# A change to a kernel

A Trainium2 kernel in raw Bass. Each change is traced through the code before it is run; then its result is given, and at the end why.

## The inputs

From the reference program:

~~~python
D_MODEL = 1024
BATCH = 1
SEQ = 512
DEPTH = 2
DEC_BATCH = 8
DEC_SEQ = 1
PAST_LEN = 2048
PAGE_SIZE = 128
N_META = 16
N_HEADS = 8
HEAD_DIM = 64
N_KV_HEADS = 4
GROUP = N_HEADS // N_KV_HEADS
ROT_DIM = HEAD_DIM // 4
ROPE_THETA = 500000.0
ATT_W = N_HEADS * HEAD_DIM
KV_W = N_KV_HEADS * HEAD_DIM
N_IDX_HEADS = 8
IDX_DIM = 64
IDX_ROT_DIM = IDX_DIM // 4
IDX_W_SCALE = (N_IDX_HEADS * IDX_DIM) ** -0.5
TOPK_MAX = 256
QBLOCK = 128
N_REC_HEADS = 4
REC_KEY_DIM = 128
REC_VAL_DIM = 128
REC_W = N_REC_HEADS * REC_KEY_DIM
REC_V = N_REC_HEADS * REC_VAL_DIM
REC_CHUNK = 64
D_FF = -(-8 * D_MODEL // (3 * 256)) * 256
EPS = 1e-6
SPLIT_SIZES = (ATT_W, KV_W, KV_W, N_IDX_HEADS * IDX_DIM, IDX_DIM, N_IDX_HEADS,
               REC_W, REC_W, REC_V, REC_V, D_MODEL, D_MODEL)
D_IN = sum(SPLIT_SIZES)
kernel_name = "meta_dsa_hgrn2_gated_hybrid_step"
_drawn_inputs = setup_inputs
def setup_inputs(seed: int = 0) -> dict:
    key = jax.random.key(seed)
    ks = jax.random.split(key, 24)
    f32 = jnp.float32
    n_pages = PAST_LEN // PAGE_SIZE
    n_pool = (DEC_BATCH * n_pages * 5) // 4
    def nrm(k, shape, scale):
        return jax.random.normal(k, shape, f32) * scale
    def gain(k, shape):
        return 1.0 + 0.01 * jax.random.normal(k, shape, f32)
    page_table = jax.random.permutation(ks[7], n_pool)[:DEC_BATCH * n_pages].reshape(DEC_BATCH, n_pages).astype(jnp.int32)
    return {
        "x_prompt": nrm(ks[0], (BATCH, SEQ, D_MODEL), 1.0),
        "x_sample": nrm(ks[1], (DEC_BATCH, DEC_SEQ, D_MODEL), 1.0),
        "cache_k": nrm(ks[2], (DEPTH, n_pool, PAGE_SIZE, N_KV_HEADS, HEAD_DIM), 1.0),
        "cache_v": nrm(ks[3], (DEPTH, n_pool, PAGE_SIZE, N_KV_HEADS, HEAD_DIM), 1.0),
        "cache_idx_k": nrm(ks[4], (DEPTH, n_pool, PAGE_SIZE, IDX_DIM), 1.0),
        "state_rec": nrm(ks[5], (DEPTH, DEC_BATCH, N_REC_HEADS, REC_KEY_DIM, REC_VAL_DIM), 0.5),
        "page_table": page_table,
        "meta_tokens": nrm(ks[6], (N_META, D_MODEL), 1.0),
        "w_in": nrm(ks[8], (DEPTH, D_MODEL, D_IN), D_MODEL ** -0.5),
        "norm_mix": gain(ks[9], (DEPTH, D_MODEL)),
        "q_norm": gain(ks[10], (DEPTH, HEAD_DIM)),
        "k_norm": gain(ks[11], (DEPTH, HEAD_DIM)),
        "lb_raw": nrm(ks[12], (DEPTH, REC_W), 0.1),
        "rec_norm": gain(ks[13], (DEPTH, REC_VAL_DIM)),
        "w_pa": nrm(ks[14], (DEPTH, ATT_W, D_MODEL), ATT_W ** -0.5),
        "w_pb": nrm(ks[15], (DEPTH, REC_V, D_MODEL), REC_V ** -0.5),
        "w_o": nrm(ks[16], (DEPTH, D_MODEL, D_MODEL), D_MODEL ** -0.5),
        "norm_ffn": gain(ks[17], (DEPTH, D_MODEL)),
        "w_gu": nrm(ks[18], (DEPTH, D_MODEL, 2 * D_FF), D_MODEL ** -0.5),
        "w_down": nrm(ks[19], (DEPTH, D_FF, D_MODEL), D_FF ** -0.5),
    }
def setup_inputs(seed=0):
    import zlib
    import numpy as np
    out = dict(_drawn_inputs(seed))
    spreads = {}
    factors = {'norm_mix': 4.014, 'q_norm': 8.0, 'k_norm': 5.218, 'rec_norm': 8.0, 'norm_ffn': 4.936}
    for name, (base, spread) in spreads.items():
        noise = np.random.default_rng([zlib.crc32(name.encode()), seed]).standard_normal(out[name].shape)
        drawn = base * np.exp(spread * noise) if base else spread * noise
        out[name] = __import__('jax').numpy.asarray(drawn.astype(out[name].dtype))
    for name, factor in factors.items():
        out[name] = (out[name] * factor).astype(out[name].dtype)
    return out
~~~

## The kernel

This version passes the check below. Parts that the changes do not touch are left out, as marked.

~~~python
def constants():
    import numpy as np
    P, T, TP = 128, 536, 528
    parts, where, at = [], {}, 0
    def add(name, a):
        nonlocal at
        full = np.zeros((P, a.shape[1]), np.float32)
        full[: a.shape[0]] = a
        where[name] = (at, a.shape[0], a.shape[1])
        parts.append(full)
        at += a.shape[1]
    i = np.arange(P)
# ... lines 13 to 36 left out
    add("not_last", np.where(i[:, None] % 16 == 15, 0.0, -3.4028235e38))
    resident = at
# ... lines 39 to 54 left out
def build(nc, t, out):
# ... lines 56 to 61 left out
    P = 128
# ... lines 63 to 65 left out
    TP = NP + META
# ... lines 67 to 71 left out
    EPS, NEG, PICKED = 1e-6, -1e30, -3e38
    IDX_SCALE = (8 * 64) ** -0.5
    ATT_SCALE = 64 ** -0.5
    TILES = [(128 * j, min(128, TP - 128 * j)) for j in range(5)]
    TILES_ALL = TILES[:4] + [(512, 24)]
    WIDTH = [128, 256, 384, 512, 528]
    SC_AT = [0, 0, 256, 640, 1152]
    COUNT = 1000
    HALVES = [64, 32, 16, 8, 4, 2, 1]
    A_TILES = [12, 8, 9, 10, 11, 4, 5, 0, 1, 2, 3, 6, 7]
    UA, UB, UC, UP, UO = 0, 16, 32, 48, 64
# ... lines 83 to 85 left out
    UNITS = 148
# ... lines 87 to 96 left out
    for r in range(8):
        if r < 7:
            items.append(("key_turn", r + 1))
        items += [("key_dots", r)] + IN_ROUND.get(r, [])
# ... lines 101 to 104 left out
    BEHIND = {7: ["new_flag", ("slots", 0), ("slots", 1)], 8: [("slots", 2), ("slots", 3)], 13: [("sel_turn", 0)],
              14: [("sel_dots", 0), ("sel_turn", 1)], 15: [("sel_dots", 1), ("sel_turn", 2)],
              16: [("sel_dots", 2), ("sel_turn", 3)], 17: [("sel_dots", 3)], 18: ["sel_rows"],
              19: [("v_turn", 0)], 20: [("v_turn", 1)], 21: ["sel_probs"], 22: ["sel_pv"], 23: ["sel_swap", ("v_turn", 2)]}
    MID = {19: "sel_rows", 21: "sel_probs", 23: "sel_swap"}
    for n in sorted(BEHIND):
        items += BEHIND[n]
    BLOCKS = 17
    STEPS = 20
    rec = ["v_sample", "k_sample", ("diagonal", 0), ("diagonal", 1), ("v_turn", 3), ("v_turn", 4)]
# ... lines 115 to 121 left out
    BLK = [(0, 0), (0, 1), (0, 2), (0, 4), (0, 3)] + [(n2, j) for n2 in range(1, 4) for j in range(4)]
    PE_AHEAD = {1: [("diagonal", 0)], 2: [("diagonal", 1)], 4: [("level", 0, 0)], 6: [("level", 1, 0)],
                7: [("level", 2, 0)], 9: [("level", 3, 0), ("level_tail", 3)], 10: [("level", 4, 0), ("level_tail", 4)],
                12: [("level", 5, 0), ("level_tail", 5)], 13: [("level", 6, 0), ("level_tail", 6)]}
    PE_AMID = {3: [("v_turn", 3), ("v_turn", 4)], 4: [("level", 0, 1)],
# ... lines 127 to 136 left out
    ACT_BEHIND = {0: ["v_sample", "k_sample"], 2: [("exp", 0, 0)], 3: [("v_turn", 3), ("v_turn", 4)], 4: [("exp", 1, 1)],
# ... lines 138 to 165 left out
    with ctx:
        def sb(name, shape, dt=f32):
            return ctx.enter_context(nc.sbuf_tensor(name, shape, dt))
# ... lines 169 to 171 left out
        raw = [sb(f"raw{i}", [P, 8, P]) for i in range(4)]
# ... lines 173 to 179 left out
        eps = sb("eps", [P, 1])
# ... lines 181 to 200 left out
        flag = sb("flag", [NB, 1])
        row_base = sb("row_base", [P, 1])
        s_tok = sb("s_tok", [NB, 328])
        w_tok = sb("w_tok", [P, 5, 8])
        w_page = sb("w_page", [P, 8, 8])
        w_new = sb("w_new", [NB, 8, 8])
        swapped = sb("swapped", [P, 8, NB])
        q_idx = sb("q_idx", [P, P])
        q_sel = sb("q_sel", [P, 2, NB, 8])
        sc_page = sb("sc_page", [P, P + 1])
        new_tmp = sb("new_tmp", [NB, 64])
        sel_s = sb("sel_s", [P, 2, 64])
        sel_p = sb("sel_p", [64, 260])
        sel_c = sb("sel_c", [64, 4])
# ... lines 215 to 221 stand in the diff
        size = nc.sbuf_usable_end - base
        normed = nc.alloc_sbuf_tensor_at("normed", [P, 2, KT, T], f32r, offset=base_n)
        def place(name, shape, offset, dt=f32):
            n = 1
            for d in shape[1:]:
                n *= d
            n *= 1 if dt == u8 else 4
            assert offset + n <= size, (name, offset + n, size)
            return nc.alloc_sbuf_tensor_at(name, shape, dt, offset=base + offset)
        TB = T * 4
        A = place("proj_att", [P, 13, T], 0)
        PB0 = 29248
        B = place("proj_rec", [P, 16, T], PB0)
        idx_pages = place("idx_pages", [P, 2, 2048], PB0)
# ... lines 236 to 258 left out
        E = place("E", [P, 2, TP], o_ss)
# ... lines 260 to 273 left out
        X = [X0, X1, X2]
# ... lines 275 to 305 left out
        def C(name, rows=None):
            at, r, c = where[name]
            return cst[0:(rows or r), at:at + c]
        raw_ready = [sem(f"raw_ready{i}") for i in range(4)]
        hi_done, lo_done = sem("hi_done"), sem("lo_done")
# ... lines 311 to 315 left out
        qk_drained = [sem(f"qk_drained{i}") for i in range(2)]
        turn_filled = [sem(f"turn_filled{i}") for i in range(2)]
# ... lines 318 to 320 left out
        S = {n: sem(n) for n in (
# ... lines 322 to 325 left out
            "masks_ready setup rows_ready k_gathered0 k_gathered1 k_gathered2 k_gathered3 v_gathered exps recips probs pv_filled pv_drained keys state_cleared tail_filled tail_drained rank_filled sample_filled sample_drained mask_final mask_copied att_hi att_lo q_sel_ready "
# ... lines 327 to 332 left out
        def wait(eng, name, L, per, n):
            eng.wait_ge(S[name], L * per + n)
        def hold(eng):
            eng.sem_inc(S["held"], 1)
# ... lines 337 to 341 left out
        def wait_drained(eng, L, item):
            eng.wait_ge(drained[ITEM[item] % 2], L * (ITEMS // 2) + ITEM[item] // 2 + 2)
        def rec_full(n):
            return rec[n][0] in ("diagonal", "level")
        def rec_tile(name):
            n = REC[name]
            return work[1][:, :] if rec_full(n) else work[1][:, 512 * (n % 2):512 * (n % 2) + 512]
        def wait_rec_filled(eng, L, name):
            eng.wait_ge(rec_filled[REC[name] % 2], L * REC_ODD[REC[name] % 2] + REC[name] // 2 + 1)
            return rec_tile(name)
        def wait_rec_drained(eng, L, name):
            eng.wait_ge(rec_drained[REC[name] % 2], L * REC_ODD[REC[name] % 2] + REC[name] // 2 + 1)
        def turn_tile_of(s):
            return work[0][:, 512 * s:512 * s + 512]
        def last_turn(s):
# ... lines 357 to 362 stand in the diff
        def squared(h):
            return sq[:, h, :] if h < 2 else tmp[:, h - 2, :]
        def rank_tile(h, half):
            return work[1][:, 512 * half:512 * half + 512] if h == 3 else acc[half][:, 1, :]
        def sample_tile(h):
            return work[0][:, 512 * (h // 3) + 128:512 * (h // 3) + 136]
        class Order:
            def __init__(self, eng, s, L, per):
                self.eng, self.s, self.L, self.per, self.n = eng, s, L, per, 0
            def __call__(self, ins):
                ins.then_inc(self.s, 1)
                self.n += 1
            def settle(self):
                self.eng.wait_ge(self.s, self.L * self.per + self.n)
            def end(self, start=0):
                assert self.n == self.per, ("signals a layer", self.n, "declared", self.per)
        VEC, SCA = t["steps"]
        def wait_unit(eng, L, u):
            eng.wait_ge(unit_done, L * UNITS + u + 3)
# ... lines 382 to 389 left out
        block = ctx.enter_context(nc.Block())
        @block.sync
        def _(sync):
            sync.sem_inc(hi_done, 4)
            sync.sem_inc(lo_done, 4)
            sync.sem_inc(unit_done, 2)
            for i in range(2):
                sync.sem_inc(qk_drained[i], 1)
# ... lines 398 to 411 left out
            def load_params():
                for l in range(DEPTH):
                    for at, src, n in ((0, t["norm_mix"][l], KT), (8, t["norm_ffn"][l], KT), (18, t["rec_norm"][l], 1),
                                       (19, t["lb_raw"][l], 4)):
                        if l or at:
                            sync.dma_start(params[:, l, at:at + n], src.rearrange("(k p) -> p k", p=P),
                                           allow_slow_non_contiguous=True).then_inc(S["loads_ready"], 16)
                    for at, src in ((16, t["q_norm"][l]), (17, t["k_norm"][l])):
                        for half in range(2):
                            sync.dma_start(params[64 * half:64 * half + 64, l, at:at + 1],
# ... lines 422 to 427 left out
            for L in range(DEPTH):
                def load(u, q, slot, src, kt):
                    sync.wait_ge(hi_done, L * UNITS + u + 1)
                    sync.wait_ge(lo_done, L * UNITS + u + 1)
                    if isinstance(u, int):
                        hold(sync)
                    sync.dma_start(raw[slot][:, 0:kt, :], src).then_inc(raw_ready[slot], 16)
                def cols(w, col, lo=0, kt=KT):
                    return w[ds(L, 1), lo * P:(lo + kt) * P, ds(col, P)].rearrange("l (k p) n -> p (l k) n", p=P)
# ... lines 437 to 444 left out
                for n in range(13, 16):
                    sync.wait_ge(lo_done, L * UNITS + n + 1)
# ... lines 447 to 450 left out
                with sync.Fori(0, 4) as g:
                    for i in range(4):
                        load(UC + g * 4 + i, UC // 4 + g, i,
# ... lines 454 to 476 left out
                for dst, lo, n in ((kp, 0, 256), (vp, 256, 256), (kip, 512, 64)):
                    d = dst[ds(L, 1), 0, :, :].rearrange("l t c -> (l t) c")
                    sync.dma_start(d[0:512, :].rearrange("(j p) c -> p j c", p=P), tok[:, 0:4, lo:lo + n])\
                        .then_inc(S["tok_stored"], 16)
                    sync.dma_start(d[512:528, :], tok[0:16, 4, lo:lo + n]).then_inc(S["tok_stored"], 16)
                for dst, lo, n in ((ksm, 0, 256), (vsm, 256, 256), (kism, 512, 64)):
                    sync.dma_start(dst[ds(L, 1), :, 0, :].rearrange("l b c -> (l b) c"), tok[16:24, 4, lo:lo + n])\
                        .then_inc(S["tok_stored"], 16)
                for h in range(4):
# ... lines 486 to 489 left out
                    else:
                        sync.wait_ge(S["s0_stored"], L * 64 + 16 * (h - 1))
                        hold(sync)
                        wait(sync, "pv_filled", L, BLOCKS, 14 + h)
# ... lines 494 to 549 left out
        def _(pool):
            for L in range(DEPTH):
                def rest(u, slot, kt):
                    s = slot % 2
                    pool.wait_ge(hi_done, L * UNITS + u + 5)
                    pool.tensor_tensor(w_lo[s][:, 0:kt, :], raw[slot][:, 0:kt, :], w_hi[s][:, 0:kt, :].bitcast(f32),
                                       ALU.subtract).then_inc(lo_done, 1)
# ... lines 557 to 598 left out
                pool.wait_ge(raw_ready[1], L * (UNITS // 4 * 16) + 3 * 16 + 16)
                pool.wait_ge(raw_ready[2], L * (UNITS // 4 * 16) + 3 * 16 + 16)
                pool.wait_ge(raw_ready[3], L * (UNITS // 4 * 16) + 3 * 16 + 16)
                hold(pool)
                pool.drain().then_inc(lo_done, 3)
# ... lines 604 to 624 left out
                wait_unit(pool, L, UC + 15)
# ... lines 626 to 641 left out
        def _(pe):
            ident = C("ident")
            def transpose(dst, src):
                k = src.shape[0]
                return pe.transpose(dst, src, ident[0:k, 0:k])
# ... lines 647 to 656 left out
            for L in range(DEPTH):
# ... lines 658 to 664 left out
                def unit_part(u, s, k_at, k_end, kt, mov, k0, o, q, start=True, stop=True, fresh=None):
                    if k_at == 0:
                        pe.wait_ge(lo_done, L * UNITS + u + 5)
# ... lines 668 to 690 left out
                def rope_item(n):
# ... lines 692 to 694 left out
                    else:
                        at = A_TILES.index(n)
                        pe.wait_ge(taken[at % 2], L * (OUTS // 2) + at // 2 + 2)
# ... lines 698 to 739 left out
                def key_turn(r):
# ... lines 741 to 743 left out
                    for m in range(8):
                        lo = (r % 2) * 1024 + m * P
                        mm = transpose(ps[:, m * P:(m + 1) * P], idx_pages[:, q % 2, lo:lo + P])
# ... lines 747 to 758 left out
                for r in range(8):
# ... lines 760 to 764 left out
                    for step in IN_ROUND.get(r, ()):
# ... lines 766 to 801 left out
                for j in range(1, 5):
                    r0, n = TILES[j]
                    w = min(512, WIDTH[j])
# ... lines 805 to 834 left out
                def slots(r):
                    ps = begin(("slots", r))
                    for m in range(4):
                        half, b = r // 2, 4 * (r % 2) + m
                        at = (m // 2) * 512 + (m % 2) * 137
                        mm = pe.matmul(ps[:, at:at + 137], slot_b[:, b, half, :], lists[:, :], start=True, stop=True)
# ... lines 841 to 893 left out
                def v_turn(c):
                    r0, n = TILES[c]
                    ps = begin(("v_turn", c))
                    for h in range(4):
                        mm = transpose(ps[0:n, h * P:(h + 1) * P], B[:, 8 + h, r0:r0 + n])
                    finish(mm, ("v_turn", c))
                def sel_swap():
                    ps = begin("sel_swap")
# ... lines 902 to 904 left out
                    finish(mm, "sel_swap")
                sample_step = {"slots": slots, "sel_turn": sel_turn, "sel_dots": sel_dots, "new_flag": new_flag,
                               "v_turn": v_turn, "sel_rows": sel_rows, "sel_probs": sel_probs, "sel_swap": sel_swap}
                for n in range(24):
# ... lines 909 to 918 left out
                    for step in BEHIND.get(n, ()):
                        if step in ("sel_rows", "sel_probs", "sel_pv", "sel_swap"):
# ... lines 921 to 926 left out
                def qk(block):
                    n2, j = BLK[block]
                    r0, n = TILES[j]
                    for s in range(2):
                        pe.wait_ge(qk_drained[s], L * BLOCKS + block + 1)
                    hold(pe)
                    for c in range(0, WIDTH[j], 512):
                        w = min(512, WIDTH[j] - c)
                        for m in range(4) if j == 4 else [n2]:
                            for s in range(2):
                                p0 = 64 * s
                                key = A[p0:p0 + 64, 4 + m // 2, :] if 64 * (m % 2) == p0 else k_dup[p0:p0 + 64, m // 2, :]
                                query = A[p0:p0 + 64, m, r0:r0 + n]
                                if j == 4:
                                    query = A[p0:p0 + 64, :, :].rearrange("p a t -> p (a t)")[:, m * T + r0:m * T + r0 + 32]
                                out_rows = acc[s][32 * m:32 * m + 32, c // 512, 0:w] if j == 4 else acc[s][0:n, c // 512, 0:w]
                                mm = pe.matmul(out_rows, query, key[:, c:c + w], start=True, stop=True)
                                if c + w == WIDTH[j] and (j < 4 or m == 3):
                                    mm.then_inc(qk_filled[s], 1)
                def turn(block, s):
                    n2, j = BLK[block]
                    ps = turn_tile_of(s)
                    if L * BLOCKS + block:
                        pe.wait_ge(turn_drained[s], L * BLOCKS + block)
                        wait(pe, "pv_drained", L, BLOCKS, block)
                    wait(pe, "probs", L, 2 * BLOCKS, 2 * block + s + 1)
                    hold(pe)
# ... lines 954 to 960 stand in the diff
                    n, ps = TILES[j][1], pv_tile()
                    for s in range(2):
                        pe.wait_ge(turn_drained[s], L * BLOCKS + block + 1)
                    hold(pe)
                    for m in range(4) if j == 4 else [n2]:
                        at = m * n if j == 4 else 0
                        for c in range(j + 1):
                            w = min(P, WIDTH[j] - c * P)
                            for s in range(2):
                                right = short_turned(s)[0:w, c * 64 + at:c * 64 + at + n] if j == 4 else pT[0:w, s, c, 0:n]
                                mm = pe.matmul(ps[64 * s:64 * s + 64, at:at + n], tok[0:w, c, 256 + m * 64:320 + m * 64],
                                               right, start=c == 0, stop=c == j)
                    if block in SAMPLE_OF:
                        mm = rec_sample(SAMPLE_OF[block])
# ... lines 975 to 984 left out
                def sample_turn(name):
                    ps = rec_begin(name)
                    if name == "k_sample":
                        wait(pe, "keys", L, 4, 4)
                    src = B[:, 8:12, TP:T] if name == "v_sample" else K[:, :, TP:T]
# ... lines 990 to 992 left out
                def late_v_turn(c):
                    r0, n = TILES[c]
                    ps = rec_begin(("v_turn", c))
                    for h in range(4):
                        mm = transpose(ps[0:n, h * P:(h + 1) * P], B[:, 8 + h, r0:r0 + n])
                    rec_finish(mm, ("v_turn", c))
# ... lines 999 to 1006 left out
                def level(lev, hp):
                    ps, at = rec_begin(("level", lev, hp)), X[lev % 3]
                    wait(pe, "lev_ready", L, 14, 2 * lev + 2)
                    for m in range(8):
                        h, c = 2 * hp + m // 4, m % 4
                        mm = pe.matmul(ps[:, m * P:(m + 1) * P], at[:, h, c * P:(c + 1) * P], at[:, h, c * P:(c + 1) * P],
# ... lines 1013 to 1023 left out
                def rank1(h):
                    if h == 0:
                        wait_rec_drained(pe, L, "k_sample")
# ... lines 1027 to 1043 left out
                def late_sample(h):
                    wait(pe, "pv_drained", L, BLOCKS, BLOCKS)
# ... lines 1046 to 1053 left out
                def chunk_out(c):
# ... lines 1055 to 1058 left out
                    if c >= 3:
                        wait_rec_drained(pe, L, ("v_turn", c))
# ... lines 1061 to 1067 left out
                    ps = rec_begin(("state", c))
                    wait_rec_drained(pe, L, ("decayed", c))
                    for h in range(4):
                        mm = pe.matmul(ps[:, h * P:(h + 1) * P], decayed[0:n, c % 2, h * P:(h + 1) * P],
                                       v_tok[0:n, c, h * P:(h + 1) * P], start=True, stop=True)
                    rec_finish(mm, ("state", c))
                rec_step = {"v_turn": late_v_turn, "diagonal": diagonal, "level": level, "level_tail": level_tail,
                            "rank1": rank1, "rec_sample": late_sample, "decayed": chunk_decayed, "rec_out": chunk_out, "state": chunk_state}
                def rec_steps(steps):
                    for step in steps:
                        if isinstance(step, tuple):
                            rec_step[step[0]](*step[1:])
                        else:
                            sample_turn(step)
                pe.wait_ge(taken[0], L * (OUTS // 2) + OP // 2 + 1)
# ... lines 1083 to 1092 stand in the diff
                        hold(pe)
                        rec_steps(["v_sample", "k_sample"])
# ... lines 1095 to 1100 stand in the diff
                    rec_steps(PE_BEHIND.get(block, ()))
                wait(pe, "pv_drained", L, BLOCKS, BLOCKS)
                wait(pe, "tail_drained", L, 5, 5)
                wait(pe, "s0_ready", L, 32, 24)
                hold(pe)
                wait(pe, "att_hi", L, 4, 4)
                wait(pe, "att_lo", L, 4, 4)
                hold(pe)
                def att_unit(n):
                    unit(UP + n, n % 2, 4, att_hl, 0, n % 2, OP // 2 + n // 2)
                att_unit(0)
                late_sample(2)
                att_unit(1)
                rank1(3)
                att_unit(2)
# ... lines 1116 to 1170 left out
                if ITEM.get("none") is not None:
# ... lines 1172 to 1181 left out
        def _(act):
            def drain_x(k):
                act.wait_ge(S["x_turned"], k + 1)
                act.activation(x[:, k, :], acc[k % 2][:, :, :].rearrange("p a b -> p (a b)")[:, 0:T], ACT.Copy)\
                    .then_inc(S["x_ready"], 1)
            def split(L, u, slot, q, kt=KT):
                act.wait_ge(raw_ready[slot], L * (UNITS // 4 * 16) + q * 16 + 16)
                act.wait_ge(unit_done, L * UNITS + u + 1)
                act.activation(w_hi[slot % 2][:, 0:kt, :], raw[slot][:, 0:kt, :], ACT.Copy).then_inc(hi_done, 1)
            def gain_hi(k, gain):
                act.activation(normed[:, 0, k, :], x[:, k, :], ACT.Copy, scale=gain).then_inc(S["normed_hi"], 1)
# ... lines 1193 to 1206 left out
            for L in range(DEPTH):
                so = Order(act, S["scalar_order"], L, SCA)
                def drain_to(dst, item, func=ACT.Copy, src=None, **kw):
                    ps = wait_filled(act, L, item)
                    act.activation(dst, ps if src is None else src, func, **kw).then_inc(drained[slot_of(item)], 1)
                def root(item):
                    drain_to(halves(rnorm[:, :]), item, ACT.Sqrt, pair(work[slot_of(item)]), scale=1.0 / DM, bias=eps[:, 0:1])
# ... lines 1214 to 1224 left out
                def qk_square(m):
                    at = A_TILES.index(order[m])
                    act.wait_ge(taken[at % 2], L * (OUTS // 2) + at // 2 + 2)
# ... lines 1228 to 1230 left out
                def head_root(m):
# ... lines 1232 to 1234 left out
                    drain_to(halves(std[:, :]), ("sumsq", n), ACT.Sqrt, pair(work[slot_of(("sumsq", n))]),
                             scale=1.0 / 64, bias=eps[:, 0:1])
# ... lines 1237 to 1244 left out
                for n in range(3, 8):
                    split_front(n)
                    if L == 0 and n == 3:
                        act.wait_ge(S["masks_ready"], 2)
                        act.activation(lb_tmp[:, 2:4, :], lb_tmp[:, 0:2, :], ACT.Exp).then_inc(S["bounds_exp"], 1)
# ... lines 1250 to 1264 left out
                for r in range(8):
# ... lines 1266 to 1274 left out
                    for step in IN_ROUND.get(r, ()):
# ... lines 1276 to 1304 left out
                for j in range(1, 5):
                    n = TILES[j][1]
                    for h in range(8):
# ... lines 1308 to 1310 left out
                        w = min(512, WIDTH[j])
# ... lines 1312 to 1314 left out
                def sel_turn(r):
# ... lines 1316 to 1320 left out
                    so(act.activation(sel_turned[0], ps[:, 0:512], ACT.Copy))
                    act.activation(sel_turned[1], ps[:, 512:1024], ACT.Copy).then_inc(drained[slot_of(("sel_turn", r))], 1)
                def sel_exp():
                    wait(act, "sel_exp", L, 1, 1)
                    act.activation(sel_p[:, 0:257], sel_p[:, 0:257], ACT.Exp, bias=sel_c[:, 1:2], scale=ATT_SCALE,
                                   accum_out=sel_c[:, 2:3]).then_inc(S["sel_out"], 1)
                def behind(n):
                    for step in BEHIND.get(n, ()):
                        if step[0] == "sel_turn":
                            sel_turn(step[1])
                        if step[0] == "v_turn":
# ... lines 1332 to 1337 left out
                            wait(act, "forget", L, 4, h + 1)
                            act.activation(log_f[:, h, :], B[:, 4 + h, 0:TP], ACT.Ln).then_inc(S["log_forget"], 1)
                for n in range(7, 16):
                    rec_unit(n)
                    if n >= 8:
                        behind(n - 8)
                def spill_gate(n):
                    wait(act, "gate_acted", L, 16, n + 1)
                    hold(act)
                    act.dma_start(gate_dram[n // 2, :, n % 2, :], gate_out[:, n % 2, :])\
                        .then_inc(S[f"gate_spilled{n % 2}"], 16)
                for n in range(16):
                    split(L, UC + n + 2, (n + 2) % 4, (UC + n + 2) // 4, KT if n < 14 else 4)
                    act.wait_ge(taken[n % 2], L * (OUTS // 2) + (OC + n) // 2 + 2)
                    hold(act)
# ... lines 1353 to 1359 stand in the diff
                def rec_drain(dst, name, src=None):
                    ps = wait_rec_filled(act, L, name)
                    act.activation(dst, ps if src is None else src(ps), ACT.Copy).then_inc(rec_drained[REC[name] % 2], 1)
                def att_drain(block):
                    n2, j = BLK[block]
                    r0, n = TILES[j]
                    wait(act, "pv_filled", L, BLOCKS, block + 1)
                    if block in SAMPLE_OF:
                        act.activation(B[:, 8 + SAMPLE_OF[block], TP:T], sample_tile(SAMPLE_OF[block]), ACT.Copy)\
                            .then_inc(S["sample_drained"], 1)
                    if j == 4:
                        act.activation(A[:, 0:4, r0:r0 + n], pv_tile()[:, 0:4 * n].rearrange("p (m t) -> p m t", t=n), ACT.Copy)\
                            .then_inc(S["pv_drained"], 1)
                    else:
                        act.activation(A[:, n2, r0:r0 + n], pv_tile()[:, 0:n], ACT.Copy).then_inc(S["pv_drained"], 1)
                def late_v_drain(c):
# ... lines 1376 to 1378 left out
                    rec_drain(v_tok[0:n, c, :], ("v_turn", c), lambda ps: ps[0:n, :])
                def level_exp(lev, half):
                    hs, w = HALVES[lev], (512 if HALVES[lev] >= 16 else TP)
                    wait(act, "lev_diff", L, 14, 2 * lev + half + 1)
                    at = X[lev % 3][:, :, 0:w].rearrange("p h (b c) -> p h b c", c=2 * hs)
                    at = at[:, :, :, 0:hs] if half else at[:, :, :, hs:]
                    act.activation(at, at, ACT.Exp).then_inc(S["lev_exp"], 1)
                def last_decays():
                    wait(act, "decay_sum", L, 20, 20)
                    so(act.activation(last_decay[:, :, 0:4],
                                      B[:, 4:8, 0:512].rearrange("p h (c t) -> p h c t", t=P)[:, :, :, P - 1], ACT.Exp))
                    so(act.activation(last_decay[:, :, 4:5], B[:, 4:8, TP - 1:TP], ACT.Exp))
                def key_exp(c):
# ... lines 1392 to 1394 left out
                    for h in range(4):
                        act.activation(X1[:, h, r0:r0 + n], B[:, 4 + h, r0:r0 + n], ACT.Exp, scale=-1.0,
                                       bias=B[:, 4 + h, r0 + n - 1:r0 + n]).then_inc(S["k_exp"], 1)
                def query_exp():
                    wait_rec_filled(act, L, ("level", 5, 1))
                    wait(act, "tail_filled", L, 5, TAILS.index(5) + 1)
                    act.activation(X2[:, :, :], B[:, 4:8, 0:TP], ACT.Exp).then_inc(S["decay_last"], 1)
# ... lines 1402 to 1404 left out
                def sample_drain(h):
                    wait(act, "sample_filled", L, 2, h - 1)
                    act.activation(B[:, 8 + h, TP:T], sample_tile(h), ACT.Copy).then_inc(S["sample_drained"], 1)
# ... lines 1408 to 1411 left out
                rec_step = {"exp": level_exp, "key_exp": key_exp, "v_turn": late_v_drain, "decayed": decayed_drain,
                            "rec_out": out_drain, "rec_sample": sample_drain}
                def rec_steps(steps):
                    for step in steps:
                        if isinstance(step, tuple):
                            rec_step[step[0]](*step[1:])
                        elif step == "last_decay":
                            last_decays()
                        elif step == "query_exp":
                            query_exp()
                        elif step == "att_hi":
                            att_high()
                        else:
                            rec_drain((v_s if step == "v_sample" else k_s)[:, :], step, lambda ps: ps[0:NB, :])
                def att_high():
                    wait(act, "pv_drained", L, BLOCKS, BLOCKS)
                    wait(act, "att_ready", L, 4, 4)
                    act.wait_ge(S["tok_stored"], L * 144 + 144)
                    hold(act)
                    for n in range(4):
                        act.activation(att_hl[:, 0, n, :], A[:, n, :], ACT.Copy).then_inc(S["att_hi"], 1)
                def att_exps(block):
# ... lines 1434 to 1447 stand in the diff
                        if j < 4:
                            act.activation(pT[:, s, 0:j + 1, :], ps[:, 0:(j + 1) * P].rearrange("p (c t) -> p c t", t=P),
                                           ACT.Copy).then_inc(turn_drained[s], 1)
                        else:
                            so(act.activation(short_turned(s)[:, 0:256].rearrange("p (m t) -> p m t", t=16),
                                              ps.rearrange("p (m t) -> p m t", t=32)[:, :, 0:16], ACT.Copy))
# ... lines 1454 to 1467 stand in the diff
                def rec_square(h):
                    act.activation(squared(h), B[:, 8 + h, :], ACT.Square).then_inc(S["rec_squares"], 1)
                split_merge(2)
                sample_drain(2)
                split_merge(3)
                wait(act, "sample_drained", L, 4, 2)
                wait_rec_drained(act, L, ("rec_out", 4))
                wait_rec_drained(act, L, ("rec_out", 3))
                rec_square(0)
                rec_square(1)
                split_merge(4)
                sample_drain(3)
                wait(act, "sample_drained", L, 4, 4)
                rec_square(2)
                rec_square(3)
                split_merge(5)
                drain_to(halves(std[:, :]), "rec_sums", ACT.Sqrt, pair(work[slot_of("rec_sums")]), scale=1.0 / P,
                         bias=eps[:, 0:1])
                split_merge(6)
                for h in range(4):
                    wait(act, "rec_f", L, 4, h + 1)
                    act.activation(rec_hl[:, 0, h, :], B[:, 8 + h, :], ACT.Copy).then_inc(S["rec_hi"], 1)
# ... lines 1490 to 1495 left out
                for k in range(KT):
                    split_merge(k + 10)
                    wait(act, "mixed", L, 8, k + 1)
                    act.activation(merged[:, 0, k, :], mix[:, k % 2, :], ACT.Copy).then_inc(S["merged_hi"], 1)
# ... lines 1500 to 1508 left out
                for part in range(2):
                    with act.Fori(0, HID[part] // 2) as g:
                        for e in range(2):
# ... lines 1512 to 1517 left out
                            act.activation(hidden[:, 0, ds(g * 2 + e, 1), :].rearrange("p a t -> p (a t)"), act_f[:, :],
                                           ACT.Copy).then_inc(S["hid_hi"], 1)
# ... lines 1520 to 1530 left out
                so.end()
                act.wait_ge(S["act_done"], L * 22 + 22)
            for j, (r0, n) in enumerate(TILES_ALL):
# ... lines 1534 to 1536 left out
                else:
                    act.wait_ge(unit_done, DEPTH * UNITS + 2)
                act.activation(y_rows[0:n, j % 2, :], work[j % 2][0:n, :], ACT.Copy).then_inc(S["y_ready"], 1)
# ... lines 1540 to 1542 left out
        def _(vec):
            TT, TS, STT = vec.tensor_tensor, vec.tensor_scalar, vec.scalar_tensor_tensor
            vec.sem_inc(S["topk"], 1)
            vec.memset(eps[:, :], EPS).then_inc(S["setup"], 1)
# ... lines 1547 to 1566 left out
            for L in range(DEPTH):
# ... lines 1568 to 1574 left out
                def inverse_root(item):
                    wait_drained(vec, L, item)
                    vo(vec.reciprocal(rnorm[:, :], rnorm[:, :]))
# ... lines 1578 to 1595 left out
                def qk_norm(n):
                    wait_drained(vec, L, ("sumsq", n))
                    vo(vec.reciprocal(std[:, :], std[:, :]))
# ... lines 1599 to 1608 left out
                def prepare_bounds():
# ... lines 1610 to 1624 left out
                    vec.reciprocal(lb_tmp[:, 5, :], lb_tmp[:, 4, :]).then_inc(S["setup"], 1)
# ... lines 1626 to 1689 left out
                for r in range(8):
# ... lines 1691 to 1695 left out
                    for tile in {0: [("r", 5), ("n", 0)], 1: [("r", 0), ("n", 1)], 2: [("r", 1)], 3: [("n", 2)],
                                 4: [("r", 2), ("n", 3)], 5: [("r", 3)]}.get(r, ()):
# ... lines 1698 to 1731 left out
                def count_trial():
                    vo.settle()
                    vec.tensor_scalar(above[:, :], sc_page[:, :], trial[:, 0:1].bitcast(f32), None, ALU.is_ge, ALU.add,
                                      accum_out=counts[:, 0:1]).then_inc(S["count_ready"], 1)
# ... lines 1736 to 1747 left out
                def gate_part(n):
# ... lines 1749 to 1751 left out
                    take(scaled(gate_out[:, n % 2, :], n, UC + n, OC + n), OC + n)
# ... lines 1753 to 1766 left out
                for j in range(1, 5):
                    n, w = TILES[j][1], min(512, WIDTH[j])
# ... lines 1769 to 1786 left out
                    tail = sc[0:n, SC_AT[j] + r0:SC_AT[j] + WIDTH[j]]
# ... lines 1788 to 1881 left out
                def sel_rows():
# ... lines 1883 to 1894 left out
                    TS(sel_c[:, 1:2], sel_c[:, 0:1], -ATT_SCALE, None, ALU.mult).then_inc(S["sel_exp"], 1)
                def sel_weights():
                    wait(vec, "sel_out", L, 1, 1)
                    vo(vec.reciprocal(sel_c[:, 3:4], sel_c[:, 2:3]))
# ... lines 1899 to 1911 left out
                def sel_swap():
                    ps = wait_filled(vec, L, "sel_swap")
# ... lines 1914 to 1918 left out
                    vec.drain().then_inc(drained[slot_of("sel_swap")], 1)
# ... lines 1920 to 1929 left out
                def score_tile(j):
                    return sc[0:TILES[j][1], SC_AT[j]:SC_AT[j] + WIDTH[j]]
# ... lines 1932 to 1962 left out
                for n in range(10, 24):
# ... lines 1964 to 1974 left out
                    if n - 1 in (18, 19, 20, 21, 22):
                        (sel_rows, sel_weights, sel_probs, sel_pv, sel_swap)[n - 19]()
# ... lines 1977 to 2035 left out
                def decayed_keys(hp):
                    at = slice(2 * hp, 2 * hp + 2)
                    if hp == 0:
                        wait(vec, "k_exp", L, 20, 20)
                    TT(X1[:, at, :], X1[:, at, :], K[:, at, 0:TP], ALU.mult).then_inc(S["k_decayed"], 1)
                def decayed_queries(hp):
                    at = slice(2 * hp, 2 * hp + 2)
# ... lines 2043 to 2045 left out
                    TT(B[:, at, 0:TP], X2[:, at, :], B[:, at, 0:TP], ALU.mult).then_inc(S["q_decayed"], 1)
                def make_v_blk(h):
                    if h == 0:
                        wait_rec_drained(vec, L, "v_sample")
# ... lines 2050 to 2077 left out
                            "scores": level_scores, "tail": tail_scores,
                            "decayed_keys": decayed_keys, "decayed_queries": decayed_queries, "v_blk": make_v_blk, "state": state_step, "sample_state": sample_state}
                rec_once = {"keys": make_keys, "att_lo": att_low}
                def rec_steps(steps):
                    for step in steps:
                        if isinstance(step, tuple):
                            rec_step[step[0]](*step[1:])
                        else:
                            rec_once[step]()
                def att_scores(block):
                    j, w = BLK[block][1], WIDTH[BLK[block][1]]
                    mask = sc[:, SC_AT[j]:SC_AT[j] + w] if j else C("causal")
                    if j == 4:
                        vec.wait_ge(S["mask_copied"], L * 112 + 112)
                        hold(vec)
# ... lines 2093 to 2110 stand in the diff
                    if k == 0:
                        vec.wait_ge(S["gate_back0"], L * 16 + 16)
                        hold(vec)
                    take(TT(halves(att_part(k)), acc[k % 2][:, :, 0:HT], halves(gate_in(0, k)), ALU.mult), k)
                att_merge(0)
                sample_state(3)
                att_merge(1)
                att_merge(2)
                wait(vec, "sample_drained", L, 4, 4)
                wait_rec_drained(vec, L, ("rec_out", 4))
                wait_rec_drained(vec, L, ("rec_out", 3))
                hold(vec)
                for h in range(4):
                    vo(TT(B[:, 12 + h, :], B[:, 12 + h, :], B[:, 8 + h, :], ALU.mult))
                att_merge(3)
                wait_drained(vec, L, "rec_sums")
                vec.reciprocal(std[:, :], std[:, :]).then_inc(S["rec_root"], 1)
# ... lines 2128 to 2201 left out
                if ITEM.get("none") is not None:
# ... lines 2203 to 2234 left out
~~~

## The check

Each version is built for the chip and then run in the instruction-level simulator with its race detector on. The run must end, and the outputs must be finite and agree with the reference within bounds. A version can fail by a data race, a semaphore race, a deadlock, NaN or inf, wrong values, a read of memory that it has not written, or a refusal by the build. The simulator fills memory that was never written with NaN and refuses most reads of bytes that still belong to an earlier tile.

## Change 1, to the kernel above

~~~diff
--- before.py
+++ after.py
@@ -215,7 +215,7 @@
         sel_new = sb("sel_new", [64, 8])
         sel_pT = sb("sel_pT", [P, 192])
         sel_o = sb("sel_o", [P, 2, NB, 4])
-        row_st = sb("row_st", [P, 2, 4])
+        row_st = sb("row_st", [P, 2, 2, 4])
         base = (nc.sbuf_base + 63) // 64 * 64
         base_n = base
         base += 2 * KT * T * 4
@@ -357,6 +357,8 @@
             return acc[s][0:16, 1, 0:128]
         def short_turned(s):
             return pT[:, s, :, :].rearrange("p c t -> p (c t)")
+        def scores_of(block, s, lo, hi):
+            return E[:, s, lo:hi] if block % 2 else raw[2 + s][:, 4:8, :].rearrange("p k n -> p (k n)")[:, lo:hi]
         def pv_tile():
             return work[0][:, 0:128]
         tail_tile = acc[0][0:16, 1, 32:96]
@@ -954,7 +956,7 @@
                     for c in range(j + 1):
                         w = min(P, WIDTH[j] - c * P)
                         at = ps[0:w, c * P:c * P + P] if c < 4 else last_turn(s)
-                        mm = transpose(at, E[:, s, c * P:c * P + w])
+                        mm = transpose(at, scores_of(block, s, c * P, c * P + w))
                     mm.then_inc(turn_filled[s], 1)
                 def pv(block):
                     n2, j = BLK[block]
@@ -1083,10 +1085,8 @@
                 pe.wait_ge(taken[1], L * (OUTS // 2) + OP // 2 + 1)
                 hold(pe)
                 qk(0)
+                qk(1)
                 for block in range(STEPS):
-                    rec_steps(PE_AHEAD.get(block, ()))
-                    if block < BLOCKS - 1:
-                        qk(block + 1)
                     if block == 0:
                         wait_drained(pe, L, "sel_swap")
                         wait_drained(pe, L, ("v_turn", 2))
@@ -1095,6 +1095,9 @@
                     if block < BLOCKS:
                         turn(block, 0)
                         turn(block, 1)
+                    rec_steps(PE_AHEAD.get(block, ()))
+                    if block + 2 < BLOCKS:
+                        qk(block + 2)
                     rec_steps(PE_AMID.get(block, ()))
                     if block < BLOCKS:
                         pv(block)
@@ -1353,7 +1356,7 @@
                     act.activation(gate_out[:, n % 2, :], gate_out[:, n % 2, :], ACT.Sigmoid).then_inc(S["gate_acted"], 1)
                     spill_gate(n)
                     behind(n + 8)
-                so(act.activation(row_st[:, 0, 1:2], eps[:, 0:1], ACT.Exp))
+                so(act.activation(row_st[:, 0, 0, 1:2], eps[:, 0:1], ACT.Exp))
                 for e in range(2):
                     act.wait_ge(S[f"gate_spilled{e}"], L * 128 + 128)
                 hold(act)
@@ -1434,14 +1437,17 @@
                     w = WIDTH[BLK[block][1]]
                     for s in range(2):
                         act.wait_ge(qk_drained[s], L * BLOCKS + block + 2)
-                        act.activation(E[:, s, 0:w], E[:, s, 0:w], ACT.Exp, bias=row_st[:, s, 0:1],
-                                       scale=-1.0, accum_out=row_st[:, s, 2:3]).then_inc(S["exps"], 1)
+                        at, st = scores_of(block, s, 0, w), row_st[:, block % 2, s, :]
+                        act.activation(at, at, ACT.Exp, bias=st[:, 0:1], scale=-1.0, accum_out=st[:, 2:3])\
+                            .then_inc(S["exps"], 1)
                 def att_probs(block):
+                    w = WIDTH[BLK[block][1]]
+                    for s in range(2):
+                        at = scores_of(block, s, 0, w)
+                        wait(act, "recips", L, BLOCKS, block + 1)
+                        act.activation(at, at, ACT.Copy, scale=row_st[:, block % 2, s, 3:4]).then_inc(S["probs"], 1)
+                def att_turned(block):
                     j, w = BLK[block][1], WIDTH[BLK[block][1]]
-                    for s in range(2):
-                        wait(act, "recips", L, BLOCKS, block + 1)
-                        act.activation(E[:, s, 0:w], E[:, s, 0:w], ACT.Copy, scale=row_st[:, s, 3:4])\
-                            .then_inc(S["probs"], 1)
                     for s in range(2):
                         act.wait_ge(turn_filled[s], L * BLOCKS + block + 1)
                         ps = turn_tile_of(s)
@@ -1454,14 +1460,18 @@
                             act.activation(short_turned(s)[0:16, 256:320].rearrange("p (m t) -> p m t", t=16),
                                            last_turn(s).rearrange("p (m t) -> p m t", t=32)[:, :, 0:16],
                                            ACT.Copy).then_inc(turn_drained[s], 1)
+                att_exps(0)
+                att_probs(0)
                 for block in range(STEPS):
-                    if block < BLOCKS:
-                        att_exps(block)
-                    if 0 < block <= BLOCKS:
-                        att_drain(block - 1)
+                    if block + 1 < BLOCKS:
+                        att_exps(block + 1)
                     rec_steps(ACT_AHEAD.get(block, ()))
                     if block < BLOCKS:
-                        att_probs(block)
+                        att_turned(block)
+                    if block + 1 < BLOCKS:
+                        att_probs(block + 1)
+                    if block < BLOCKS:
+                        att_drain(block)
                     rec_steps(ACT_BEHIND.get(block, ()))
                 def split_merge(n):
                     split(L, UP + n, n % 4, UP // 4 + n // 4, 4 if n < 2 * KT else KT)
@@ -2093,18 +2103,26 @@
                     for s in range(2):
                         vec.wait_ge(qk_filled[s], L * BLOCKS + block + 1)
                         ps = acc[s][:, :, :].rearrange("p a b -> p (a b)")
-                        if block:
-                            vec.wait_ge(turn_filled[s], L * BLOCKS + block)
+                        if block >= 2:
+                            vec.wait_ge(turn_filled[s], L * BLOCKS + block - 1)
                         hold(vec)
-                        vec.tensor_tensor_reduce(E[:, s, 0:w], ps[:, 0:w], mask, -ATT_SCALE, 3e38,
-                                                 ALU.add, ALU.min, row_st[:, s, 0:1]).then_inc(qk_drained[s], 1)
+                        vec.tensor_tensor_reduce(scores_of(block, s, 0, w), ps[:, 0:w], mask, -ATT_SCALE, 3e38,
+                                                 ALU.add, ALU.min, row_st[:, block % 2, s, 0:1])\
+                            .then_inc(qk_drained[s], 1)
+                def att_recips(block):
+                    st = row_st[:, block % 2, :, :]
+                    wait(vec, "exps", L, 2 * BLOCKS, 2 * block + 2)
+                    vec.reciprocal(st[:, :, 3], st[:, :, 2]).then_inc(S["recips"], 1)
+                vec.wait_ge(lo_done, L * UNITS + UC + 15 + 5)
+                att_scores(0)
                 for block in range(STEPS):
-                    if block < BLOCKS:
-                        att_scores(block)
+                    if block == 0:
+                        att_recips(0)
+                    if block + 1 < BLOCKS:
+                        att_scores(block + 1)
                     rec_steps(DVE_AHEAD.get(block, ()))
-                    if block < BLOCKS:
-                        wait(vec, "exps", L, 2 * BLOCKS, 2 * block + 2)
-                        vec.reciprocal(row_st[:, :, 3], row_st[:, :, 2]).then_inc(S["recips"], 1)
+                    if block + 1 < BLOCKS:
+                        att_recips(block + 1)
                     rec_steps(DVE_BEHIND.get(block, ()))
                 def att_merge(k):
                     wait_unit(vec, L, UP + k)
~~~

### Trace

1. Hunks, in order.
- `row_st` becomes `[P, 2, 2, 4]`: 64 bytes a partition, not 32.
- `scores_of` sends odd blocks to `E` and even blocks to `raw[2+s][:, 4:8, :]`.
- `turn` transposes from `scores_of`.
- PE issues `qk(0)`, `qk(1)`; then per block: turns, `PE_AHEAD`, `qk(block+2)`, `PE_AMID`, `pv`.
- The dummy Exp writes `row_st[:, 0, 0, 1:2]`.
- ACT: `att_probs` is split from `att_turned`; `exps(b+1)`, ahead, `turned(b)`, `probs(b+1)`, `drain(b)`, behind.
- DVE: reuse wait `block - 1` from block 2; a new `lo_done` wait; `scores(b+1)`, ahead, `recips(b+1)`, behind.

2. Does the half of `raw` hold every even block? It has 4 x 128 = 512 fp32 columns. `BLK` is (0,0),(0,1),(0,2),(0,4),(0,3),(1,0)... The only 528-wide block, j = 4, has index 3, which is odd and goes to `E` with its 528 columns. Even block 4 is (0,3), 512 wide: an exact fit. The rearranged view is contiguous and starts in partition 0. `raw` takes the default f32 of `sb`, so DVE writes, ACT in-place work and PE transposes against f32 `ident` keep the types they had.

3. Who else uses `raw[2]`, `raw[3]`? Units UC+14 and UC+15 sit in slots 2 and 3 with kt = 8. ACT reads them in `split`, Pool in `rest`, which waits `hi_done >= L*UNITS + u + 5`. `rest` increments `lo_done`, preset by `sync.sem_inc(lo_done, 4)`, so unit u finished means u+5. The new wait is `UC + 15 + 5`: exactly unit UC+15, with UC+14 counted before it. PE uses the same threshold in `unit_part`. Can it stall? DVE has by then taken OC outputs that PE made from those units, so the count is already reached.

4. Do later loads hit columns 4:8? `split` for UP+n uses 4 if n < 16, and att units use kt 4, so `raw[slot][:, 0:4, :]` takes bytes 0..2047 and the scores bytes 2048..4095. The first 8-deep load into slot 2 is UP+18, which needs `lo_done >= UP + 19`, that is unit UP+14, whose split ACT issues in `split_merge(14)`, after the attention loop. ACT has then seen `turn_filled` of block 16, so PE has finished reading. The UP load line itself is left out, but the 512-row weights fix its depth.

5. Reuse of a score buffer. `scores(b)` overwrites what block b-2 held; `turn_filled[s] >= L*17 + b - 1` means turns 0..b-2 are done. b=2: at least 1, turn(0). b=9: at least 8, turn(7). b=16: at least 15, turn(14). Blocks 0 and 1 skip it: block 0 has `lo_done`, block 1 is the first use of `E`, later than before. Turn follows `probs`, hence `exps`, so the in-place writes are behind it too.

6. `row_st` by parity. Column 0 is rewritten by `scores(b)` after turn(b-2), so the `exps(b-2)` read is over. Column 2 is rewritten by `exps(b)`; ACT had waited `recips` of b-2 before `probs(b-2)`. Column 3 is rewritten by `recips(b)` after DVE saw both `turn_filled` values, which follow `probs(b-2)`. ACT's own write-then-read between `exps` and `probs` passes through `exps >= 2b+2` and `recips >= b+1`. `st[:, :, 3]` and `st[:, :, 2]` are both [P,2]. The dummy's column 1 is read by no printed line.

7. Semaphore counts. `qk_drained` starts at 1: `qk(1)` needs 2, after `scores(0)`; `qk(2)` needs 3, after `scores(1)`, which DVE runs in block 0. ACT's `exps(b)` needs b+2, after `scores(b)`. Last trip: `qk(16)` in block 14 needs 17, given by `scores(15)`. Each counter keeps one incrementing engine and 17 (or 34) a layer.

8. Start-up: could the three engines wait in a ring? DVE `scores(0)`, ACT `exps(0)`, DVE `recips(0)`, ACT `probs(0)`; PE `qk(1)`, turn(0). DVE `scores(1)` needs `qk(1)` only, ACT `exps(1)` follows, then `turned(0)`. No ring. Middle, b=7: turn(7) needs `probs(7)`, `drain(6)`, `turned(6)`, all from ACT's block 6; `qk(9)` needs `scores(8)`, at the head of DVE's block 7; `drain(7)` needs `pv(7)`, which needs `turned(7)`, earlier on ACT. Last: block 16 turns, pv, drain.

9. PSUM. `qk` with j < 4 writes bank 0 of `acc[s]`; `last_turn` is bank 1, used only by block 3. ACT drains it while PE may write `qk(5)` and DVE read block 4, both in bank 0. Does turn(3) overwrite unread scores in bank 1? It waits `probs(3)`, behind `scores(3)`. In `work[0]`, turn(b) waits `turn_drained` and `pv_drained >= b`, and pv(b) waits both drains of b.

10. `qk(3)` now runs before diagonal 1. Would a tail in `tail_tile` (`acc[0]`, bank 1) meet it? The printed `level_tail` steps are at blocks 9 and later; the fifth tail and the body of `diagonal` are left out. Previously `qk(3)` directly followed diagonal 1 on PE with no tail wait, which argues against a tail there.

11. Queries overwritten by drains: `drain(b)` writes `A[:, n2, r0:r0+n]`. `qk(3)` reads 32 columns from 512, spilling into columns 0:8 of slots 1 to 4; slots 1 to 3 there are written only by `drain(5)`, `(9)`, `(13)`. Later `qk` reads other tiles. No clash.

12. Recurrence steps. Ahead steps all move later in their own engine's order. One link tightens: ACT behind-steps of b now follow `drain(b)`, hence PE's `PE_AMID(b)`. If an amid step needed an ACT behind-step of the same block, it would hang. Printed cases: amid 3 is v_turn 3 and 4, whose tiles are opposite halves of `work[1]`, drained in ACT behind 3; the next user, level 0, is in block 4. v_sample and k_sample are drained behind block 0 and needed by diagonal 0 in block 1. Amid 4 is level (0,1), which needs level (0,0) drained; the `rec_step` tables give `scores` to DVE. Its place in the DVE list, and the rest of `PE_AMID`, are left out, so this stays open without a finding.

13. Space grows 32 bytes, up to 64 after rounding; the total cannot be formed. The `mask_copied` wait moves one block earlier, and nothing printed makes it depend on attention.

14. Weighing: no printed line gives a fault. The riskiest new access is the DVE write into `raw[2+s][:, 4:8, :]`, closed by `vec.wait_ge(lo_done, L * UNITS + UC + 15 + 5)` together with the 4-deep UP units. The remaining doubt is a hang through the unseen amid and behind tables. The forecast is a pass.

Verdict before the run: it passes the check (chance of passing: 73 in 100).

### Result

The version passed the check. It also gave the right result on a Trainium2 chip.

## Why change 1 passed

A near version deadlocked:

~~~text
DeadlockException: Deadlock detected!
simulate(): machine quiescent with 26 timeline(s) still parked — deadlock:
  core 0 I-13576: parked on SemWait { wait: SyncWait { sync_type: semaphore, id: 115, ant_name: Some("qk_drained0"), wait_mode: sem_ge_imm, wait_value: Some(3), wait_reg: None }, receive_overhead_ns: 8 }
  core 0 I-1502: parked on SemWait { wait: SyncWait { sync_type: semaphore, id: 104, ant_name: Some("hi_done"), wait_mode: sem_ge_reg, wait_value: None, wait_reg: Some("Pool_tmp_1499") }, receive_overhead_ns: 35 }
[cut]
~~~

From that version to this one:

~~~diff
--- before.py
+++ after.py
@@ -1086,10 +1086,11 @@
                 hold(pe)
                 qk(0)
-                wait_drained(pe, L, "sel_swap")
-                wait_drained(pe, L, ("v_turn", 2))
-                hold(pe)
-                rec_steps(["v_sample", "k_sample"])
                 qk(1)
                 for block in range(STEPS):
+                    if block == 0:
+                        wait_drained(pe, L, "sel_swap")
+                        wait_drained(pe, L, ("v_turn", 2))
+                        hold(pe)
+                        rec_steps(["v_sample", "k_sample"])
                     if block < BLOCKS:
                         turn(block, 0)
~~~

The tightest place is the start of the pipeline. DVE now issues `att_scores(1)` before block 0's `DVE_AHEAD` and `DVE_BEHIND` steps, and it waits for `qk(1)` through `qk_filled`. Before `turn(0)`, PE runs `rec_steps(["v_sample", "k_sample"])`, and `k_sample` waits `wait(pe, "keys", L, 4, 4)`.

The keys come from DVE's `rec_once` entry `make_keys`. The DVE lists are left out, but the kernel before the change bounds its place: its block 1 scores wait for `turn(0)`, which follows `k_sample` on PE, so the keys are made by block 0's lists.

The new order keeps `qk(1)` ahead of `k_sample`. PE issues `qk(1)`, DVE finishes the scores and reaches the keys, and PE goes on.

The near version put `k_sample` before `qk(1)`. PE then waits for keys, and DVE waits for `qk(1)` before it can make them. `qk_drained0` stays at 2: preset 1 plus block 0. The parked wait for 3 is likely ACT's `att_exps(1)`, since PE would not reach `qk(2)`; the message names no engine there. The `hi_done` wait likely follows from the stalled ACT.

The rule is the code's: each engine meets its waits in program order.

The trace in hindsight. The forecast was right, but the deciding ring was missed. Step 8 reached "No ring" by listing "PE `qk(1)`, turn(0)"; between them stand the waits for `sel_swap` and `v_turn` 2 and the sample steps, with `k_sample` waiting for `keys`. Step 12 treated only the draining of those tiles. Its "One link tightens" is false: DVE's ahead and behind steps of block b now also follow `scores(b+1)`, hence `qk(b+1)`, and that is the link which the near version closed into a ring.

Step 7 is false in "Each counter keeps one incrementing engine": `qk_drained` is also incremented by sync, once, as its preset.

Steps 10 and 12 rested on left-out lines: the body of `diagonal`, the fifth tail, and the rest of the amid and behind tables. The simulator pass settles the possible hang of step 12 and the tail doubt of step 10 for the simulated run. The correct chip result is separate evidence.

To carry over. When a software-pipelined loop moves one engine's next-block work ahead of its side steps, list every wait the partner engine meets before feeding that work, one-time start-up steps included, and check that none needs a side step now queued behind it.
